# Attention output pass: when the PSUM accumulator is created and how the deferred weight-times-value steps bind their per-half state

A Trainium2 kernel in Tile, reviewed for correctness before it was run.

## The reference

~~~python
import math
import jax, jax.numpy as jnp
from jax import lax
import numpy as np
D_MODEL = 1024
BATCH = 1
SEQ = 1024
DEPTH = 1
SSM_D_INNER = D_MODEL
SSM_HEAD_DIM = 64
SSM_HEADS = SSM_D_INNER // SSM_HEAD_DIM
SSM_GROUPS = 4
SSM_STATE = 128
SSM_CONV = 4
SSM_CHUNK = 128
SSM_CONV_DIM = SSM_D_INNER + 2 * SSM_GROUPS * SSM_STATE
ATT_D = D_MODEL
ATT_HEAD_DIM = 64
ATT_HEADS = ATT_D // ATT_HEAD_DIM
ATT_BLOCK = 128
RMS_EPS = 1e-6
IN_SPLITS = (SSM_D_INNER, SSM_CONV_DIM, SSM_HEADS, ATT_D, ATT_D, ATT_D, ATT_HEADS, ATT_D, D_MODEL, D_MODEL)
IN_COLS = SSM_D_INNER + SSM_CONV_DIM + SSM_HEADS + 4 * ATT_D + ATT_HEADS + 2 * D_MODEL
kernel_name = 'hybrid_ssd_fox_gated_merge'
def _offsets(sizes):
    out, acc = [], 0
    for s in sizes[:-1]:
        acc += s
        out.append(acc)
    return out
def _rmsnorm(x, g):
    xf = x.astype(jnp.float32)
    y = xf * lax.rsqrt(jnp.mean(xf * xf, axis=-1, keepdims=True) + RMS_EPS) * g.astype(jnp.float32)
    return y.astype(x.dtype)
def _causal_dwconv(u, w, b):
    y = lax.conv_general_dilated(u, w[:, None, :].astype(u.dtype), window_strides=(1,),
                                 padding=((SSM_CONV - 1, 0),),
                                 dimension_numbers=('NWC', 'WIO', 'NWC'),
                                 feature_group_count=u.shape[-1])
    return y + b.astype(u.dtype)
def _ssd_chunked(xs, dt, a, b_mat, c_mat, d_skip):
    bsz, seqlen, n_heads, p = xs.shape
    g, n = b_mat.shape[2], b_mat.shape[3]
    r = n_heads // g
    nc = seqlen // SSM_CHUNK
    q = SSM_CHUNK
    xdt = (xs * dt[..., None]).reshape(bsz, nc, q, g, r, p)
    bc = b_mat.reshape(bsz, nc, q, g, n)
    cc = c_mat.reshape(bsz, nc, q, g, n)
    da_cs = jnp.cumsum((dt * a).reshape(bsz, nc, q, g, r), axis=2)
    causal = jnp.tril(jnp.ones((q, q), dtype=bool))
    seg = da_cs[:, :, :, None] - da_cs[:, :, None, :]
    decay = jnp.exp(jnp.where(causal[None, None, :, :, None, None], seg, -jnp.inf))
    cb = jnp.einsum('bclgn,bcsgn->bclsg', cc, bc)
    y_diag = jnp.einsum('bclsgr,bcsgrp->bclgrp', cb[..., None] * decay, xdt)
    to_end = jnp.exp(da_cs[:, :, -1:] - da_cs)
    states = jnp.einsum('bcsgn,bcsgrp->bcgrpn', bc, xdt * to_end[..., None])
    chunk_decay = jnp.exp(da_cs[:, :, -1])
    def step(carry, inp):
        st, dec = inp
        return carry * dec[..., None, None] + st, carry
    init = jnp.zeros((bsz, g, r, p, n), states.dtype)
    _, prev = lax.scan(step, init, (jnp.moveaxis(states, 1, 0), jnp.moveaxis(chunk_decay, 1, 0)))
    prev = jnp.moveaxis(prev, 0, 1)
    y_off = jnp.einsum('bclgn,bcgrpn->bclgrp', cc, prev) * jnp.exp(da_cs)[..., None]
    y = (y_diag + y_off).reshape(bsz, seqlen, n_heads, p)
    return y + xs * d_skip[:, None]
def _forgetting_attention(q, k, v, log_f):
    seqlen = q.shape[2]
    scale = ATT_HEAD_DIM ** -0.5
    fcum = jnp.cumsum(log_f, axis=-1)
    outs = []
    for blk in range(seqlen // ATT_BLOCK):
        q0, q1 = blk * ATT_BLOCK, (blk + 1) * ATT_BLOCK
        s = jnp.einsum('bhqd,bhkd->bhqk', q[:, :, q0:q1], k[:, :, :q1]).astype(jnp.float32) * scale
        s = s + fcum[:, :, q0:q1, None] - fcum[:, :, None, :q1]
        qpos = q0 + jnp.arange(ATT_BLOCK)
        kpos = jnp.arange(q1)
        s = jnp.where(kpos[None, :] <= qpos[:, None], s, -jnp.inf)
        prob = jax.nn.softmax(s, axis=-1)
        outs.append(jnp.einsum('bhqk,bhkd->bhqd', prob.astype(v.dtype), v[:, :, :q1]))
    return jnp.concatenate(outs, axis=2)
def _hybrid_layer(x, pre_g, w_in, conv_w, conv_b, dt_bias, a_log, d_skip, ssm_norm_g,
                  fgate_b, w_branch_ssm, w_branch_att, w_out, post_g):
    bsz, seqlen, _ = x.shape
    f32 = jnp.float32
    h = _rmsnorm(x, pre_g)
    proj = jnp.einsum('bld,de->ble', h, w_in)
    z_ssm, xbc, dt_raw, q, k, v, f_raw, z_att, g_ssm, g_att = jnp.split(proj, _offsets(IN_SPLITS), axis=-1)
    xbc = jax.nn.silu(_causal_dwconv(xbc, conv_w, conv_b))
    gn = SSM_GROUPS * SSM_STATE
    xs, b_ssm, c_ssm = jnp.split(xbc, [SSM_D_INNER, SSM_D_INNER + gn], axis=-1)
    dt = jax.nn.softplus(dt_raw.astype(f32) + dt_bias.astype(f32))
    a = -jnp.exp(a_log.astype(f32))
    y = _ssd_chunked(xs.astype(f32).reshape(bsz, seqlen, SSM_HEADS, SSM_HEAD_DIM), dt, a,
                     b_ssm.astype(f32).reshape(bsz, seqlen, SSM_GROUPS, SSM_STATE),
                     c_ssm.astype(f32).reshape(bsz, seqlen, SSM_GROUPS, SSM_STATE),
                     d_skip.astype(f32))
    yg = (y.reshape(bsz, seqlen, SSM_D_INNER) * jax.nn.silu(z_ssm.astype(f32)))
    yg = yg.reshape(bsz, seqlen, SSM_GROUPS, SSM_D_INNER // SSM_GROUPS)
    yg = yg * lax.rsqrt(jnp.mean(yg * yg, axis=-1, keepdims=True) + RMS_EPS)
    y_ssm = (yg.reshape(bsz, seqlen, SSM_D_INNER) * ssm_norm_g.astype(f32)).astype(x.dtype)
    def heads(t):
        return t.reshape(bsz, seqlen, ATT_HEADS, ATT_HEAD_DIM).transpose(0, 2, 1, 3)
    log_f = jax.nn.log_sigmoid(f_raw.astype(f32) + fgate_b.astype(f32)).transpose(0, 2, 1)
    o = _forgetting_attention(heads(q), heads(k), heads(v), log_f)
    o = o.transpose(0, 2, 1, 3).reshape(bsz, seqlen, ATT_D)
    y_att = (o.astype(f32) * jax.nn.silu(z_att.astype(f32))).astype(x.dtype)
    p_ssm = jnp.einsum('ble,ed->bld', y_ssm, w_branch_ssm)
    p_att = jnp.einsum('ble,ed->bld', y_att, w_branch_att)
    merged = jax.nn.sigmoid(g_ssm) * p_ssm + jax.nn.sigmoid(g_att) * p_att
    out = jnp.einsum('bld,de->ble', merged, w_out)
    return x + _rmsnorm(out, post_g)
def setup_inputs(seed: int = 0) -> dict:
    key = jax.random.key(seed)
    ks = jax.random.split(key, 16)
    f32 = jnp.float32
    nl = DEPTH
    nrm = jax.random.normal
    x = nrm(ks[0], (BATCH, SEQ, D_MODEL), f32)
    pre_norm_g = 1.0 + 0.05 * nrm(ks[1], (nl, D_MODEL), f32)
    w_in = nrm(ks[2], (nl, D_MODEL, IN_COLS), f32) * D_MODEL ** -0.5
    conv_w = nrm(ks[3], (nl, SSM_CONV, SSM_CONV_DIM), f32) * SSM_CONV ** -0.5
    conv_b = 0.02 * nrm(ks[4], (nl, SSM_CONV_DIM), f32)
    dt0 = jnp.exp(jax.random.uniform(ks[5], (nl, SSM_HEADS), f32, minval=math.log(1e-3), maxval=math.log(1e-1)))
    dt_bias = dt0 + jnp.log(-jnp.expm1(-dt0))
    a_log = jnp.log(jax.random.uniform(ks[6], (nl, SSM_HEADS), f32, minval=1.0, maxval=16.0))
    d_skip = 1.0 + 0.1 * nrm(ks[7], (nl, SSM_HEADS), f32)
    ssm_norm_g = 1.0 + 0.05 * nrm(ks[8], (nl, SSM_D_INNER), f32)
    fgate_b = jax.random.uniform(ks[9], (nl, ATT_HEADS), f32, minval=1.0, maxval=4.0)
    w_branch_ssm = nrm(ks[10], (nl, SSM_D_INNER, D_MODEL), f32) * SSM_D_INNER ** -0.5
    w_branch_att = nrm(ks[11], (nl, ATT_D, D_MODEL), f32) * ATT_D ** -0.5
    w_out = nrm(ks[12], (nl, D_MODEL, D_MODEL), f32) * D_MODEL ** -0.5
    post_norm_g = 1.0 + 0.05 * nrm(ks[13], (nl, D_MODEL), f32)
    return {'x': x, 'pre_norm_g': pre_norm_g, 'w_in': w_in, 'conv_w': conv_w, 'conv_b': conv_b,
            'dt_bias': dt_bias, 'a_log': a_log, 'd_skip': d_skip, 'ssm_norm_g': ssm_norm_g,
            'fgate_b': fgate_b, 'w_branch_ssm': w_branch_ssm, 'w_branch_att': w_branch_att,
            'w_out': w_out, 'post_norm_g': post_norm_g}
def reference(x, pre_norm_g, w_in, conv_w, conv_b, dt_bias, a_log, d_skip, ssm_norm_g,
              fgate_b, w_branch_ssm, w_branch_att, w_out, post_norm_g):
    for i in range(DEPTH):
        x = _hybrid_layer(x, pre_norm_g[i], w_in[i], conv_w[i], conv_b[i], dt_bias[i], a_log[i],
                          d_skip[i], ssm_norm_g[i], fgate_b[i], w_branch_ssm[i], w_branch_att[i],
                          w_out[i], post_norm_g[i])
    return x
_drawn_inputs = setup_inputs
def setup_inputs(seed=0):
    import zlib
    import numpy as np
    out = dict(_drawn_inputs(seed))
    spreads = {}
    factors = {'conv_b': 2.977}
    for name, (base, spread) in spreads.items():
        noise = np.random.default_rng([zlib.crc32(name.encode()), seed]).standard_normal(out[name].shape)
        drawn = base * np.exp(spread * noise) if base else spread * noise
        out[name] = __import__('jax').numpy.asarray(drawn.astype(out[name].dtype))
    for name, factor in factors.items():
        out[name] = (out[name] * factor).astype(out[name].dtype)
    return out
~~~

## The kernel before

This version read memory that it had not written, or went out of bounds:

~~~text
RuntimeError: Attempt to read data for psum tensor av_6615 (id: 251) accessed memory that's potentially conflicting with
  - av_6392 (line 796, id: 230)
~~~

Parts that the change does not touch are left out, as marked.

~~~python
import itertools
from contextlib import ExitStack
import concourse.bass as bass
from concourse import mybir
from concourse._compat import with_exitstack
from concourse.masks import make_identity
F32 = mybir.dt.float32
F32R = mybir.dt.float32r
BF16 = mybir.dt.bfloat16
AF = mybir.ActivationFunctionType
ALU = mybir.AluOpType
AX = mybir.AxisListType
PSUM = bass.MemoryType.PSUM
P = 128
T = 1024
D = 1024
NK = D // P
KH = NK // 2
NT = T // P
HALF = 512
NG = 4
HEADS = 16
EPS = 1e-6
NEG = -1.0e30
OFF_Z, OFF_X, OFF_DT = 0, 1024, 3072
OFF_B, OFF_C = 2048, 2560
OFF_Q, OFF_K, OFF_V, OFF_F = 3088, 4112, 5136, 6160
OFF_ZA, OFF_GS, OFF_GA = 6176, 7200, 8224
# ... lines 29 to 42 left out
_COLS = _unit_columns()
_UNIT = {key: i for i, key in enumerate(_COLS)}
def _interleave(main, main_cost, fill, fill_cost):
# ... lines 46 to 49 left out
    while any(live):
        w = 0 if done[0] / cost[0] <= done[1] / cost[1] else 1
        if not live[w]:
            w = 1 - w
        try:
# ... lines 55 to 67 left out
def hybrid_layer(ctx: ExitStack, tc, a, out):
    nc = tc.nc
    const = ctx.enter_context(tc.tile_pool(name="const", bufs=1))
    gp = ctx.enter_context(tc.tile_pool(name="gp", bufs=4))
    ident = const.tile([P, P], F32, name="ident")
    make_identity(nc, ident)
    onesr = const.tile([P, P], F32R, name="onesr")
    ones = onesr.bitcast(F32)
    nc.vector.memset(ones, 1.0)
    tri = const.tile([P, P], F32, name="tri")
    nc.gpsimd.affine_select(tri, ones, [[1, P]], ALU.is_ge, 0.0, base=0, channel_multiplier=-1)
    stri = const.tile([P, P], F32, name="stri")
    nc.gpsimd.affine_select(stri, ones, [[-1, P]], ALU.is_gt, 0.0, base=0, channel_multiplier=1)
    cst = const.tile([P, 128], F32, name="cst")
# ... lines 82 to 89 left out
    epst = const.tile([P, 1], F32, name="epst")
    nc.vector.memset(epst, EPS)
    warm = const.tile([P, 1], F32, name="warm")
    nc.scalar.activation(warm, epst, AF.Sqrt)
    eps4 = const.tile([P, 1], F32, name="eps4")
# ... lines 95 to 117 left out
    def small(name="th"):
        return gp.tile([P, HALF], F32, tag="th", name=name)
    nfcol = const.tile([P, NT, HEADS], F32, name="nfcol")
    phase_a = ExitStack()
    wp = phase_a.enter_context(tc.tile_pool(name="wp", bufs=1))
    pj = phase_a.enter_context(tc.tile_pool(name="pj", bufs=1, space=PSUM))
    second = ExitStack()
    pjx = second.enter_context(tc.tile_pool(name="pjx", bufs=1, space=PSUM, side="right"))
    xp = phase_a.enter_context(tc.tile_pool(name="xp", bufs=1))
    XOPS = ("b11", "b21", "-b22", "t1", "-t2", "t3", "t4")
    xop = {
        n: tuple(xp.tile([P, KH, HALF], F32R, name=f"x{i}{part}") for part in "hl") for i, n in enumerate(XOPS)
# ... lines 130 to 136 left out
    class Pair:
# ... lines 138 to 140 left out
        def load(self, names):
            for n in names:
                t = wp.tile([P, KH, P], F32, tag="raw", bufs=6, name="raw")
                nc.sync.dma_start(t, column_halves(self.keys[int(n[1]) - 1])[int(n[2]) - 1])
                self.raw[n] = t
        def split(self, which, src):
            op = wp.tile([P, 2, KH, P], F32R, tag="wop", bufs=4, name="wop")
# ... lines 148 to 150 left out
        def total(self, x, y):
            t = wp.tile([P, KH, P], F32, tag="sum", bufs=2, name="sum")
# ... lines 153 to 184 left out
        def keep(self, ps):
            s = wp.tile([P, HALF], F32, tag="s", bufs=3, name="s")
            nc.scalar.activation(s, ps, AF.Copy)
            return s
        def give(self, unit, ch, ps, s=None, how=None):
            dst, post = self.handlers[unit]
            d = dst(ch)
            if s is None:
# ... lines 193 to 200 left out
        def do(self, which):
            if which == 1:
                self.b = self.bank.tile([P, HALF], F32, tag="b", bufs=1, name="pb")
                yield from self.matmuls(self.b, 1, "b11", True)
                self.k1 = self.keep(self.b)
            elif which == 2:
                ps = pj.tile([P, HALF], F32, tag="d", bufs=1, name="pd")
# ... lines 208 to 212 left out
            elif which == 5:
                self.c = pj.tile([P, HALF], F32, tag="c", bufs=1, name="pc")
# ... lines 215 to 224 left out
    class Stream:
        def __init__(self, pairs, double):
            self.pairs = pairs
            self.steps = [(pairs[0], 1)]
            for n, (p, nxt) in enumerate(itertools.zip_longest(pairs, pairs[1:])):
                p.bank = pjx if n < double and n % 2 else pj
                early = [(nxt, 1)] if n + 1 < double else []
                late = [(nxt, 1)] if n + 1 >= double and nxt is not None else []
                self.steps += [(p, 2), (p, 6), (p, 5), (p, 7)] + early + [(p, 4), (p, 3)] + late
            self.at = 0
# ... lines 235 to 241 left out
        def after(self, halves, fn):
            self.waiting.append([halves, fn])
        def half(self):
            if self.run is None:
# ... lines 246 to 272 left out
        def until(self, pair):
            last = max(n for n, (p, _) in enumerate(self.steps) if p is pair)
            while self.at <= last:
                self.half()
        def beside(self, gen):
# ... lines 278 to 312 left out
    def dt_and_f():
        def rows(tag, bufs):
            t = sp.tile([P, 4, P], F32, tag=tag, bufs=bufs, name="rows")
            return t.rearrange("p a b -> p (a b)")[0:HEADS, :]
        pair = [
            sp.tile([P, 4, P], F32, tag="csb", bufs=2, name="t").rearrange("p a b -> p (a b)") for _ in range(2)
# ... lines 319 to 322 left out
        ea = sp.tile([P, HEADS], F32, name="ea")
        nc.scalar.activation(ea, alog, AF.Exp)
        pt = pp.tile([P, HALF], F32, tag="tr", bufs=2, name="pt_df")
        for c in range(NT):
            turn(
                pt[:, c * 32 : (c + 1) * 32], dft[c // 4][0:32, (c % 4) * P : (c % 4 + 1) * P], ident[0:32, 0:32]
            )
        nc.vector.tensor_copy(u, pt[:, 0 : NT * 32].rearrange("p (c h) -> p c h", c=NT))
        yield 2
        nc.vector.scalar_tensor_tensor(w, u, -1.0, u, ALU.mult, ALU.max)
# ... lines 333 to 357 left out
        pe_ = pp.tile([P, HALF], F32, tag="tr", bufs=2, name="pt_te")
# ... lines 359 to 364 left out
        for ch in range(2):
            csr = rows("m4", 2)
            pc = pp.tile([P, HALF], F32, tag="tr", bufs=2, name="pt_cs")
            for j in range(4):
# ... lines 369 to 371 left out
            yield 2
        fc = [rows("ce", 1), rows("csb", 2)]
        for ch in range(2):
            pf = pp.tile([P, HALF], F32, tag="tr", bufs=2, name="pt_f")
# ... lines 376 to 390 left out
        pt = pp.tile([P, HALF], F32, tag="tr", bufs=2, name="pt_nf")
        for c in range(NT):
            turn(
                pt[:, c * HEADS : (c + 1) * HEADS], fc[c // 4][:, c % 4 * P : c % 4 * P + P], ident[0:HEADS, 0:HEADS]
            )
        nc.scalar.activation(nfcol, pt[:, 0 : NT * HEADS].rearrange("p (c h) -> p c h", c=NT), AF.Copy, scale=-1.0)
        yield 2
    def conv(g, name, tile_idx):
        st = {"have": set()}
        def dst(ch):
            if "u" not in st:
                st["u"] = sp.tile([P, T + 4], F32, tag="u", bufs=2, name="u")
                nc.vector.memset(st["u"][:, 0:3], 0.0)
            return st["u"][:, 3 + ch * HALF : 3 + (ch + 1) * HALF]
        def chunk(ch):
            if name not in groups[g]:
                tag = name[0:2] if name[0] == "x" else name
                groups[g][name] = sp.tile([P, T], F32, tag=tag, bufs=2 if name[0] == "x" else 1, name=name)
# ... lines 409 to 428 left out
    def values(i):
# ... lines 430 to 433 left out
        def turned_values(ch):
            tr = pp.tile([P, HALF], F32, tag="tr", bufs=2, name="tr_v")
# ... lines 436 to 443 left out
    def ssd(g):
# ... lines 445 to 447 left out
        def first(c):
            cs = slice(c * P, (c + 1) * P)
            s = at[c]
            csb = s["csb"] = sp.tile([P, 4, P], F32, tag="csb", bufs=2, name="csb")
            nc.sync.dma_start(csb, cs_dram[hs, cs].unsqueeze(0).to_broadcast([P, 4, P]))
            tr = pp.tile([P, HALF], F32, tag="tr", bufs=2, name="tr")
# ... lines 454 to 458 left out
            xdt = s["xdt"] = sp.tile([P, 4, 64], F32, tag="xdt", bufs=2, name="xdt")
# ... lines 460 to 463 left out
            cbm = sp.tile([P, P], F32, tag="cbm", bufs=2, name="cbm")
            nc.vector.tensor_tensor(cbm, tr[:, 3 * P :], tri, ALU.mult)
            if c < NT - 1:
                bn = s["bn"] = sp.tile([P, P], F32, tag="bn", bufs=2, name="bn")
                nc.scalar.activation(bn, tr[:, 2 * P : 3 * P], AF.Copy)
            m4 = s["m4"] = sp.tile([P, 4, P], F32, tag="m4", bufs=2, name="m4")
# ... lines 470 to 475 left out
        def more(c):
            cs = slice(c * P, (c + 1) * P)
            s = at[c]
            if c > 0:
                ce = s["ce"] = sp.tile([P, 4, P], F32, tag="ce", bufs=1, name="ce")
                nc.scalar.activation(ce, s["csb"], AF.Exp)
                nc.gpsimd.tensor_tensor(ce, ce, ct[:, cs].unsqueeze(1).to_broadcast([P, 4, P]), ALU.mult)
            if c < NT - 1:
                xe = s["xe"] = sp.tile([P, 4, 64], F32, tag="xe", bufs=1, name="xe")
# ... lines 485 to 487 left out
        def second(c, prev, yps):
            s = at[c]
            new = None
            if c < NT - 1:
                st = pp.tile([P, 4, 64], F32, tag="st", bufs=1, name="st")
                mm(st, s["bn"], s["xe"], start=True, stop=True)
                new = sp.tile([P, 4, 64], F32, tag="prev", bufs=3, name="new")
# ... lines 495 to 522 left out
        for c in range(NT):
# ... lines 524 to 526 left out
            if c % 2 == 0:
                yps = pp.tile([P, 2, 2 * P], F32, tag="y", bufs=1, name="yps")
# ... lines 529 to 532 left out
    def gate_and_norm(g):
        xs = [groups[g][f"xs{j}"] for j in range(2)]
        for ch in range(2):
            sl = half(ch)
            sq = []
            for j in range(2):
# ... lines 539 to 541 left out
                nc.scalar.activation(z, xs[j][:, sl], AF.Square)
                sq.append(z)
            nc.vector.tensor_tensor(sq[0], sq[0], sq[1], ALU.add)
            sqp = [sp.tile([P, 4, P], F32, tag="m4", bufs=2, name="sqp") for _ in range(2)]
# ... lines 546 to 549 left out
            pv = pp.tile([P, HALF], F32, tag="tr", bufs=2, name="pv")
            for j in range(2):
                mm(pv, onesr, sqp[j], start=(j == 0), stop=(j == 1))
            row = sp.tile([P, 4, P], F32, tag="ce", bufs=1, name="row").rearrange("p a b -> p (a b)")[0:1, :]
            nc.scalar.activation(row, pv[0:1, :], AF.Identity, bias=eps4[0:1, :], scale=1.0 / 256.0)
            nc.sync.dma_start(r_dram[g : g + 1, sl], row)
        rc = sp.tile([P, NT], F32, tag="rc", bufs=1, name="rc")
# ... lines 557 to 590 left out
    with tc.tile_pool(name="pro", bufs=1, reuse_waits="tile", side="right") as pro, tc.tile_pool(
        name="prop", bufs=1, space=PSUM, reuse_waits="tile", side="right"
    ) as prop:
        wdf = pro.tile([P, NK, 32], F32, name="wdf")
        nc.scalar.dma_start(wdf, a["wdf"])
        ss = pro.tile([P, NT], F32, name="ss")
        rstd = pro.tile([P, NT], F32, name="rstd")
        low = pro.tile([P, NK, HALF], F32, name="low")
        df = [prop.tile([32, HALF], F32, name=f"df{n}") for n in range(2)]
        def tiles_of(hf):
            tiles = []
            for j in range(4):
                t = hf * 4 + j
                xt = pro.tile([P, D], F32, tag="xt", bufs=4, name="xt")
                nc.sync.dma_start(xt, a["x"][t * P : (t + 1) * P, :])
                sqt = pro.tile([P, D], BF16, tag="sqt", bufs=1, name="sqt")
                nc.scalar.activation(sqt, xt, AF.Square, accum_out=ss[:, t : t + 1])
                nc.scalar.activation(rstd[:, t : t + 1], ss[:, t : t + 1], AF.Sqrt, bias=epst, scale=1.0 / D)
                nc.vector.reciprocal(rstd[:, t : t + 1], rstd[:, t : t + 1])
                nc.vector.tensor_scalar(xt, xt, rstd[:, t : t + 1], None, ALU.mult)
                tiles.append(xt)
            return tiles
        def turned(tiles, k):
            pt = prop.tile([P, HALF], F32, tag="pt", bufs=2, name="pt")
            for j in range(4):
                turn(pt[:, j * P : (j + 1) * P], tiles[j][:, k * P : (k + 1) * P])
            return pt
        def put(name, j, src, sign=1.0):
            h, l = (p[:, j, :] for p in xop[name])
            nc.scalar.activation(h, src, AF.Copy, scale=sign)
            if sign == 1.0:
                nc.vector.tensor_tensor(l, src, h, ALU.subtract)
            else:
                nc.vector.scalar_tensor_tensor(l, src, sign, h, ALU.mult, ALU.subtract)
        tiles = tiles_of(0)
        stream = Stream(order + late, len(order))
        for k in range(NK):
            pt = turned(tiles, k)
            nc.vector.tensor_scalar(low[:, k, :], pt, preg[:, k : k + 1], None, ALU.mult)
            put("b11" if k < KH else "b21", k % KH, low[:, k, :])
            mm(df[0], wdf[:, k, :], low[:, k, :], start=(k == 0), stop=(k == NK - 1))
        tiles = tiles_of(1)
        stream.begin()
        for j in range(KH):
            hi2 = []
            for k in (j, j + KH):
                pt = turned(tiles, k)
                up = pro.tile([P, HALF], F32, tag="up", bufs=2, name="up")
                nc.scalar.activation(up, pt, AF.Copy, scale=preg[:, k : k + 1])
                mm(df[1], wdf[:, k, :], up, start=(k == 0), stop=(k == NK - 1))
                hi2.append(up)
            b11, b21, (b12, b22) = low[:, j, :], low[:, j + KH, :], hi2
            t1 = small()
            nc.vector.tensor_tensor(t1, b12, b11, ALU.subtract)
            put("t1", j, t1)
            t2 = small()
            nc.vector.tensor_tensor(t2, b22, t1, ALU.subtract)
            put("-t2", j, t2, -1.0)
            t3 = small()
            nc.vector.tensor_tensor(t3, b22, b12, ALU.subtract)
            put("t3", j, t3)
            nc.vector.tensor_tensor(t2, t2, b21, ALU.subtract)
            put("t4", j, t2)
            put("-b22", j, b22, -1.0)
            if j < 2:
                stream.halves(2)
        stream.halves(2)
        dft = [small("dft") for n in range(2)]
        for n in range(2):
            nc.scalar.activation(dft[n][0:32, :], df[n], AF.Identity, bias=bdf)
    with tc.tile_pool(name="ssm", bufs=1, reuse_waits="tile", side="right") as sp, tc.tile_pool(
        name="ssmp", bufs=1, space=PSUM, reuse_waits="tile", side="right"
    ) as pp:
        dtn = sp.tile([P, NT, 32], F32, name="dtn")
        da = sp.tile([P, NT, HEADS], F32, name="da")
        tend = sp.tile([P, NT, HEADS], F32, name="tend")
        cdec = sp.tile([P, NT, HEADS], F32, name="cdec")
        cscol = sp.tile([P, NT, HEADS], F32, name="cscol")
        norm = dt_and_f()
        for g in range(NG):
            stream.beside(norm)
            stream.until(by_group[g][2])
            stream.beside(ssd(g))
            stream.until(by_group[g][5])
            norm = gate_and_norm(g)
        stream.beside(norm)
    second.close()
    with tc.tile_pool(name="att", bufs=1, reuse_waits="tile", side="right") as ap, tc.tile_pool(
        name="attp", bufs=1, space=PSUM, reuse_waits="tile", side="right"
    ) as pp:
        rows = [slice(64 * e, 64 * e + 64) for e in range(2)]
        nones = ap.tile([P, P], F32R, name="nones")
        nc.vector.memset(nones.bitcast(F32), -1.0)
        nmr = []
        for h in range(2):
            nmr.append(ap.tile([P, HALF], F32R, name=f"nmr{h}"))
            nc.vector.memset(nmr[h].bitcast(F32), 0.0)
        def load(hp, h):
            o = {}
            for n, dram in (("kh", kh_dram), ("qh", qh_dram), ("kl", kl_dram), ("ql", ql_dram)):
                o[n] = ap.tile([P, HALF], F32R, tag=f"{n}{h}", name=n)
                nc.sync.dma_start(o[n].bitcast(F32), dram[hp, :, half(h)])
            return o
        def load_f(hp):
            fb = ap.tile([P, 2, T], F32, tag="fb", name="fb")
            nc.sync.dma_start(fb, f_dram[2 * hp : 2 * hp + 2, :].unsqueeze(0).to_broadcast([P, 2, T]))
            return fb
        def to_rows(cols, n, dst, after):
            tp = pp.tile([P, HALF], F32, tag="s", bufs=4, name="tp")
            turn(tp[0:n, 0:P], cols)
            st = ap.tile([16, P], F32, tag="st", bufs=2, name="st")
            nc.scalar.activation(st[0:n, :], tp[0:n, 0:P], AF.Copy)
            nc.sync.dma_start(dst, st[0:n, :])
            after()
        waiting = []
        def flush():
            for fn in waiting:
                fn()
            waiting.clear()
        def scores(hp, qk, fb, av_of):
            nm = [ap.tile([P, 2, NT], F32, tag=f"nm{h}", bufs=2, name="nm") for h in range(2)]
            sm = [ap.tile([P, 2, NT], F32, tag=f"sm{h}", bufs=2, name="sm") for h in range(2)]
            nr = [ap.tile([P, 2, 4], F32R, tag=f"nr{h}", bufs=2, name="nr") for h in range(2)]
            dd = ap.tile([P, 2, 2, NT], F32, tag="dd", bufs=2, name="dd")
            def unit(i, h):
                c0, c1 = h * HALF, min((h + 1) * HALF, (i + 1) * P)
                w = c1 - c0
                isl = slice(i % 4 * P, i % 4 * P + P)
                q, k = qk[i // 4], qk[h]
                if h == i // 4:
                    gsl = slice(i * P, (i + 1) * P)
                    nc.gpsimd.affine_select(
                        fb[:, :, gsl], fb[:, :, gsl], [[0, 2], [-1, P]], ALU.is_ge, -NEG, base=0, channel_multiplier=1
                    )
                s = [pp.tile([P, HALF], F32, tag="s", bufs=4, name="s") for e in range(2)]
                for m, (x, y) in enumerate((("qh", "kh"), ("qh", "kl"), ("ql", "kh"))):
                    for e in range(2):
                        mm(s[e][:, 0:w], q[x][rows[e], isl], k[y][rows[e], 0:w], start=(m == 0), stop=(m == 2))
                sf = ap.tile([P, 2, HALF], F32, tag="p", bufs=3, name="sf")
                for e in range(2):
                    nc.vector.tensor_tensor_reduce(
                        sf[:, e, 0:w], s[e][:, 0:w], fb[:, e, c0:c1], 1.0, 3.0e38, ALU.add, ALU.min,
                        nm[h][:, e, i : i + 1],
                    )
                for e in range(2):
                    nc.scalar.activation(
                        sf[:, e, 0:w], sf[:, e, 0:w], AF.Exp, scale=-1.0, bias=nm[h][:, e, i : i + 1],
                        accum_out=sm[h][:, e, i : i + 1],
                    )
            def settle(r):
                sl = slice(4 * r, 4 * r + 4)
                hs = range(r + 1)
                if r == 1:
                    nc.vector.tensor_tensor(nr[1], nm[0][:, :, sl], nm[1][:, :, sl], ALU.min)
                else:
                    nc.vector.tensor_copy(nr[0], nm[0][:, :, sl])
                for h in hs:
                    nc.vector.tensor_tensor(dd[:, h, :, sl], nr[r].bitcast(F32), nm[h][:, :, sl], ALU.subtract)
                    nc.scalar.activation(dd[:, h, :, sl], dd[:, h, :, sl], AF.Exp)
                    nc.vector.tensor_tensor(sm[h][:, :, sl], sm[h][:, :, sl], dd[:, h, :, sl], ALU.mult)
                if r == 1:
                    nc.vector.tensor_tensor(sm[0][:, :, sl], sm[0][:, :, sl], sm[1][:, :, sl], ALU.add)
            def send(r):
                def there():
                    for e in range(2):
                        nc.sync.dma_start(nmr[r][64 * e : 64 * e + 1, :].bitcast(F32), st_dram[hp, e : e + 1, half(r)])
                to_rows(
                    nr[r].bitcast(F32).rearrange("p e i -> p (e i)"), 8,
                    st_dram[hp, 0:2, half(r)].rearrange("e (i p) -> e i p", p=P), there,
                )
            def sums():
                nc.vector.tensor_scalar(sm[0], sm[0], 2.0, None, ALU.mult)
                nc.vector.reciprocal(sm[0], sm[0])
            def send_sums():
                to_rows(
                    sm[0].rearrange("p e i -> p (e i)"), 16,
                    st_dram[hp, 2:4, :].rearrange("e (i p) -> e i p", p=P), lambda: None,
                )
            unit(7, 1)
            unit(6, 1)
            yield 2
            flush()
            unit(5, 1)
            unit(4, 1)
            yield 1
            unit(7, 0)
            unit(6, 0)
            yield 2
            unit(5, 0)
            unit(4, 0)
            settle(1)
            yield 2
            unit(3, 0)
            unit(2, 0)
            yield 2
            send(1)
            unit(1, 0)
            unit(0, 0)
            settle(0)
            sums()
            waiting.append(lambda: send(0))
            waiting.append(send_sums)
            yield 2
        def outputs(hp, qk, v, more):
            for h in (1, 0):
                av = pp.tile([P, HALF], F32, tag="av", bufs=1, name="av")
                last = 4 * h + 3
                q = qk[h]
                def unit(b):
                    k = qk[b // 4]
                    bsl = slice(b % 4 * P, b % 4 * P + P)
                    o = max(b * P - h * HALF, 0)
                    w = HALF - o
                    s = [pp.tile([P, HALF], F32, tag="s", bufs=4, name="sT") for e in range(2)]
                    for m, (x, y) in enumerate((("kh", "qh"), ("kl", "qh"), ("kh", "ql"))):
                        for e in range(2):
                            mm(s[e][:, 0:w], k[x][rows[e], bsl], q[y][rows[e], o:], start=(m == 0), stop=False)
                    for e in range(2):
                        mm(s[e][:, 0:w], nones[rows[e], :], nmr[h][rows[e], o:], start=False, stop=True)
                    pt = ap.tile([P, 2, HALF], F32, tag="p", bufs=3, name="pt")
                    for e in range(2):
                        nc.scalar.activation(
                            pt[:, e, 0:w], s[e][:, 0:w], AF.Exp, scale=-1.0,
                            bias=nfcol[:, b, 2 * hp + e : 2 * hp + e + 1],
                        )
                    if b >= 4 * h:
                        nc.gpsimd.affine_select(
                            pt[:, :, 0:P], pt[:, :, 0:P], [[0, 2], [1, P]], ALU.is_ge, 0.0, base=0,
                            channel_multiplier=-1,
                        )
                    def weigh():
                        for e in range(2):
                            mm(
                                av[rows[e], o:], v[:, b, rows[e]], pt[:, e, 0:w],
                                start=(b == 0), stop=(b == last), skip_group_check=True,
                            )
                    return weigh
                def done(h=h, av=av):
                    sl = half(h)
                    z = small()
                    nc.sync.dma_start(z, za_dram[hp, :, sl])
                    rb = small()
                    for e in range(2):
                        nc.sync.dma_start(rb[rows[e], :], st_dram[hp, 2 + e : 3 + e, sl].to_broadcast([64, HALF]))
                    nc.gpsimd.tensor_tensor(z, z, rb, ALU.mult)
                    nc.vector.tensor_tensor(z, av, z, ALU.mult)
                    nc.sync.dma_start(ya_dram[hp, :, sl], z)
                for b in range(0, last + 1, 2):
                    flush()
                    waiting.append(unit(b))
                    waiting.append(unit(b + 1))
                    if b + 2 > last:
                        waiting.append(done)
                        more(h)
                    yield 2
        def load_v(hp):
            v = ap.tile([P, NT, P], F32, tag="v", name="v")
            nc.sync.dma_start(v, v_dram[hp])
            return v
        qk = {(0, h): load(0, h) for h in (1, 0)}
        fb = load_f(0)
        for hp in range(NK):
            if hp == NK - 1:
                pass
            for n, room in enumerate(scores(hp, [qk[hp, 0], qk[hp, 1]], fb, None)):
                if n == 1:
                    v = load_v(hp)
                stream.halves(room)
            if hp + 1 < NK:
                fb = load_f(hp + 1)
            def more(h):
                if hp + 1 < NK:
                    qk[hp + 1, h] = load(hp + 1, h)
            if hp + 1 < NK:
                stream.beside(outputs(hp, [qk[hp, 0], qk[hp, 1]], v, more))
        while stream.half():
            pass
        phase_a.close()
        wq = ctx.enter_context(tc.tile_pool(name="wq", bufs=2))
        pmm = ctx.enter_context(tc.tile_pool(name="pmm", bufs=2, space=PSUM))
        def load_split(src, shape):
            raw = wq.tile(shape, F32, tag="raw", name="raw")
            nc.sync.dma_start(raw, src)
            wh = wq.tile(shape, F32R, tag="wh", bufs=3, name="wh")
            nc.scalar.activation(wh, raw, AF.Copy)
            wl = wq.tile(shape, F32R, tag="wl", bufs=3, name="wl")
            nc.vector.tensor_tensor(wl, raw, wh, ALU.subtract)
            return wh, wl
        def product(src, xh, xl, evac):
            wh, wl = load_split(src, [P, NK, P])
            for ch in range(2):
                sl = half(ch)
                ps = pmm.tile([P, HALF], F32, tag="mm", name="ps_in")
                for k in range(NK):
                    mm(ps, wh[:, k, :], xh[k][:, sl], start=(k == 0), stop=False)
                    mm(ps, wh[:, k, :], xl[k][:, sl], start=False, stop=False)
                    mm(ps, wl[:, k, :], xh[k][:, sl], start=False, stop=(k == NK - 1))
                evac(ch, sl, ps)
                yield 5.2
        def split_rows(pool, dram, name):
            yh = [pool.tile([P, T], F32R, name=f"{name}h{i}") for i in range(NK)]
            yl = [pool.tile([P, T], F32R, name=f"{name}l{i}") for i in range(NK)]
            def go():
                for i in range(NK):
                    raw = wq.tile([P, T], F32, tag="raw", name="raw_y")
                    nc.sync.dma_start(raw, dram[i])
                    nc.scalar.activation(yh[i], raw, AF.Copy)
                    nc.vector.tensor_tensor(yl[i], raw, yh[i], ALU.subtract)
                    yield 1.2
            return yh, yl, go()
        brs = ExitStack()
        bs = brs.enter_context(tc.tile_pool(name="brs", bufs=1, reuse_waits="tile"))
        ysh, ysl, go = split_rows(bs, ys_dram, "ys")
        def ssm_product(i):
            def evac(ch, sl, ps):
                g = small()
                nc.sync.dma_start(g, gs_dram[i, :, sl])
                nc.vector.scalar_tensor_tensor(g, g, 1.0, ps, ALU.add, ALU.mult)
                nc.sync.dma_start(ms_dram[i, :, sl], g)
            return product(a["wbs"][i], ysh, ysl, evac)
        for _ in outputs(hp, [qk[hp, 0], qk[hp, 1]], v, more):
            for _ in range(2):
                next(go, None)
        flush()
        _run(go)
        _run(ssm_product(0))
    for i in range(1, 6):
        _run(ssm_product(i))
    with tc.tile_pool(name="brb", bufs=1, reuse_waits="tile", side="right") as bp:
        yh, yl, go = split_rows(bp, ya_dram, "ya")
        _interleave(_chain(*(ssm_product(i) for i in (6, 7))), 21.0, go, 10.0)
        brs.close()
        big = ctx.enter_context(tc.tile_pool(name="big", bufs=1, reuse_waits="tile"))
        mh = big.tile([P, NK, T], F32R, name="mh")
        ml = big.tile([P, NK, T], F32R, name="ml")
        for i in range(NK):
            def evac(ch, sl, ps, i=i):
                msr = small("msr")
                nc.sync.dma_start(msr, ms_dram[i, :, sl])
                m = small("m")
                nc.sync.dma_start(m, ga_dram[i, :, sl])
                nc.vector.scalar_tensor_tensor(m, m, 1.0, ps, ALU.add, ALU.mult)
                nc.vector.tensor_tensor(m, m, msr, ALU.add)
                nc.scalar.activation(mh[:, i, sl], m, AF.Copy)
                nc.vector.tensor_tensor(ml[:, i, sl], m, mh[:, i, sl], ALU.subtract)
            _run(product(a["wba"][i], yh, yl, evac))
    with tc.tile_pool(name="fin", bufs=1, reuse_waits="tile", side="right") as fp, tc.tile_pool(
        name="finp", bufs=6, space=PSUM, reuse_waits="tile", side="right"
    ) as pp:
        wo = [load_split(a["wo"][k * P : (k + 1) * P, :], [P, D]) for k in range(3)]
        woh = fp.tile([P, NK - 3, D], F32R, name="woh")
        wol = fp.tile([P, NK - 3, D], F32R, name="wol")
        for k in range(3, NK):
            raw = wq.tile([P, D], F32, tag="raw", name="raw")
            nc.sync.dma_start(raw, a["wo"][k * P : (k + 1) * P, :])
            nc.scalar.activation(woh[:, k - 3, :], raw, AF.Copy)
            nc.vector.tensor_tensor(wol[:, k - 3, :], raw, woh[:, k - 3, :], ALU.subtract)
            wo.append((woh[:, k - 3, :], wol[:, k - 3, :]))
        postg = fp.tile([P, D], F32, name="postg")
        nc.gpsimd.dma_start(postg, a["postg"])
        def out_mm(po, t, k, chs=(0, 1)):
            tsl = slice(t * P, (t + 1) * P)
            wh, wl = wo[k]
            for ch in chs:
                sl = half(ch)
                mm(po[ch], mh[:, k, tsl], wh[:, sl], start=(k == 0), stop=False)
                mm(po[ch], mh[:, k, tsl], wl[:, sl], start=False, stop=False)
                mm(po[ch], ml[:, k, tsl], wh[:, sl], start=False, stop=(k == NK - 1))
        def finish(po, t):
            tsl = slice(t * P, (t + 1) * P)
            xr = fp.tile([P, D], F32, tag="xr", bufs=2, name="xr")
            nc.gpsimd.dma_start(xr, a["x"][tsl, :])
            ot = fp.tile([P, D], F32, tag="ot", bufs=3, name="ot")
            sq = fp.tile([P, HALF], F32, tag="sq", bufs=2, name="sq")
            ssq = fp.tile([P, 2], F32, tag="ssq", bufs=2, name="ssq")
            for ch in range(2):
                sl = half(ch)
                nc.scalar.activation(sq, po[ch], AF.Square, accum_out=ssq[:, ch : ch + 1])
                nc.vector.tensor_tensor(ot[:, sl], po[ch], postg[:, sl], ALU.mult)
            r = ssq[:, 0:1]
            nc.vector.tensor_tensor(r, r, ssq[:, 1:2], ALU.add)
            nc.scalar.activation(r, r, AF.Sqrt, bias=eps4, scale=1.0 / D)
            nc.vector.reciprocal(r, r)
            for ch in range(2):
                sl = half(ch)
                nc.vector.scalar_tensor_tensor(ot[:, sl], ot[:, sl], r, xr[:, sl], ALU.mult, ALU.add)
                (nc.sync, nc.scalar)[ch].dma_start(out[tsl, sl], ot[:, sl])
        def out_tiles():
            return [pp.tile([P, HALF], F32, tag="po", name="po") for _ in range(2)]
        pos = [out_tiles() for t in range(3)]
        for k in range(NK):
            for t in range(3):
                out_mm(pos[t], t, k)
        for t in range(3):
            finish(pos[t], t)
        for t in range(3, NT):
            po = out_tiles()
            for ch in range(2):
                for k in range(NK):
                    out_mm(po, t, k, (ch,))
            finish(po, t)
def _layout(inp):
    import numpy as np
    f = {k: np.asarray(v) for k, v in inp.items()}
    w_in = f["w_in"][0].reshape(NK, P, -1)
    r = {"x": f["x"][0]}
    r["wu"] = np.stack([w_in[:, :, c : c + P].transpose(1, 0, 2) for c in _COLS.values()])
    wv = w_in[:, :, OFF_V : OFF_V + D].reshape(2, 4, P, 4, 2 * P)
    r["wv"] = wv.transpose(3, 0, 2, 1, 4)
    r["wdf"] = np.concatenate(
        [w_in[:, :, OFF_DT : OFF_DT + HEADS], w_in[:, :, OFF_F : OFF_F + HEADS]], axis=2
    ).transpose(1, 0, 2)
    cst = np.zeros((P, 128), np.float32)
    cst[:, 0:64] = f["conv_w"][0].reshape(4, 16, P).transpose(2, 1, 0).reshape(P, 64)
    cst[:, 64:80] = f["conv_b"][0].reshape(16, P).T
    cst[:, 80:88] = f["pre_norm_g"][0].reshape(NK, P).T
    cst[:, 88:96] = f["ssm_norm_g"][0].reshape(NK, P).T
    cst[:, 96:104] = np.repeat(f["d_skip"][0], 64).reshape(NK, P).T
    cst[:, 104:120] = f["a_log"][0]
    cst[0:16, 120] = f["dt_bias"][0]
    cst[16:32, 120] = f["fgate_b"][0]
    r["cst"] = cst
    r["postg"] = np.broadcast_to(f["post_norm_g"][0], (P, D))
    for key, name in (("wbs", "w_branch_ssm"), ("wba", "w_branch_att")):
        r[key] = f[name][0].reshape(NK, P, NK, P).transpose(2, 1, 0, 3)
    r["wo"] = f["w_out"][0]
    return {k: np.ascontiguousarray(v) for k, v in r.items()}
def kernel(**inputs):
    import concourse.bacc as bacc
    import concourse.tile as tile
    from concourse.bass_utils import run_bass_kernel_spmd
    arrays = _layout(inputs)
    nc = bacc.Bacc("TRN2", target_bir_lowering=False, num_devices=1)
    aps = {
        k: nc.dram_tensor(f"in_{k}", v.shape, mybir.dt.from_np(v.dtype), kind="ExternalInput").ap()
        for k, v in arrays.items()
    }
    o = nc.dram_tensor("out_0_dram", (T, D), F32, kind="ExternalOutput").ap()
    with tile.TileContext(nc, schedule_with_timeline_sim=True) as tc:
        hybrid_layer(tc, aps, o)
    r = run_bass_kernel_spmd(nc, [{f"in_{k}": v for k, v in arrays.items()}], core_ids=[0])
    return r.results[0]["out_0_dram"].reshape(1, T, D)
~~~

## The change

The output pass of the forgetting attention defers its probability-times-value matmuls by one step through the shared `waiting` list, so that TensorE has score matmuls to run while ScalarE computes the exponentials. The change makes each deferred step carry the state of its own half (`h`, `last`, `q` and the accumulator holder) as default arguments. It also creates the accumulator at the first deferred matmul of that half, after the previous half's `done` has been emitted. One PSUM bank under tag `av` is then meant to serve all halves of all head pairs in turn.

~~~diff
--- before.py
+++ after.py
@@ -792,12 +792,11 @@
             waiting.append(send_sums)
             yield 2
         def outputs(hp, qk, v, more):
             for h in (1, 0):
-                av = pp.tile([P, HALF], F32, tag="av", bufs=1, name="av")
                 last = 4 * h + 3
-                q = qk[h]
-                def unit(b):
+                av = []
+                def unit(b, h=h, last=last, q=qk[h], av=av):
                     k = qk[b // 4]
                     bsl = slice(b % 4 * P, b % 4 * P + P)
                     o = max(b * P - h * HALF, 0)
                     w = HALF - o
@@ -818,11 +817,13 @@
                             pt[:, :, 0:P], pt[:, :, 0:P], [[0, 2], [1, P]], ALU.is_ge, 0.0, base=0,
                             channel_multiplier=-1,
                         )
                     def weigh():
+                        if not av:
+                            av.append(pp.tile([P, HALF], F32, tag="av", bufs=1, name="av"))
                         for e in range(2):
                             mm(
-                                av[rows[e], o:], v[:, b, rows[e]], pt[:, e, 0:w],
+                                av[0][rows[e], o:], v[:, b, rows[e]], pt[:, e, 0:w],
                                 start=(b == 0), stop=(b == last), skip_group_check=True,
                             )
                     return weigh
                 def done(h=h, av=av):
@@ -832,9 +833,9 @@
                     rb = small()
                     for e in range(2):
                         nc.sync.dma_start(rb[rows[e], :], st_dram[hp, 2 + e : 3 + e, sl].to_broadcast([64, HALF]))
                     nc.gpsimd.tensor_tensor(z, z, rb, ALU.mult)
-                    nc.vector.tensor_tensor(z, av, z, ALU.mult)
+                    nc.vector.tensor_tensor(z, av[0], z, ALU.mult)
                     nc.sync.dma_start(ya_dram[hp, :, sl], z)
                 for b in range(0, last + 1, 2):
                     flush()
                     waiting.append(unit(b))
~~~

## The check

The check is the build for the chip, then a run in the instruction-level simulator with its race detector on. The run must end, and the outputs must be finite and agree with the reference within bounds. The ways it can end:

A. it passes
B. a data race: two accesses to the same memory (SBUF, PSUM or DRAM) that nothing orders, a PSUM bank conflict among them
C. a semaphore race: a wait that different increments can meet, or an increment or clear that is not ordered with a wait and can change what the wait sees
D. deadlock or hang: instructions wait on each other for ever, whether the build finds the cycle, the simulator stops, or the run times out
E. NaN or inf turns up in an output or on the way
F. wrong values: finite, but they differ from the reference by more than the check allows
G. a read of memory that was never written or still holds another tile's data, or an access out of bounds
H. the build refuses the kernel: no space, an operand or instruction that the hardware rules do not allow, or a check of the builder such as low-precision accumulation
I. the chip stops the program with an error

## The review, before the run

**Old failure.** `weigh` took `av` and `last` from the generator's scope. The steps for b=6,7 of h=1 sit in `waiting` and run in the first `flush()` of the h=0 trip. By then `av` named the new tile and `last` was 3. They therefore accumulated with `start=False` into a tile whose bytes still belonged to the old one, which matches the message. Only those two steps were affected. The h=0 leftovers (b=2,3) run after the generator ends, when its variables still hold the h=0 values.

**Accumulator `av`, bufs=1 (least trust).** The emission order for one head pair is now:
- h=1, flush at b=2: weigh 0,1 create tile A. Flushes at b=4 and b=6: weigh 2 to 5.
- h=0, flush at b=0: weigh 6,7 write A, then `done(h=1)` reads A.
- h=0, flush at b=2: weigh 0,1 create tile B.
- Next `scores`, after its first `yield 2`: weigh 2,3 write B, then `done(h=0)` reads B.

Every access to A is emitted before B's first write, so the single slot passes on cleanly. `if not av` tests the list bound to that half, so there is one tile per half. `done` holds the same list and always runs after it is filled. `av[0][rows[e], o:]` and the plain `av[0]` in the multiply index the list first, then the tile.

**Accumulation flags.** For b=0, `o = max(0 - h*HALF, 0) = 0`, so the starting matmul covers all 512 columns. e=0 and e=1 write partitions 0-63 and 64-127. The Trainium skill's PSUM page says a starting matmul clears bits only in the bank's quadrants that it writes, so the two groups do not clear each other. `stop` lands on b=7 or b=3 through the bound `last`.

**Last head pair.** `outputs` runs inside the `att` block beside `go`, and `flush()` follows, so weigh 2,3 and `done` are emitted while `pp` is still the attention pool.

**Slots of tag `p`, bufs=3.** On entering `scores(hp+1)`, two `pt` tiles are pending. `sf` of unit (7,1) takes the third slot. `sf` of (6,1) takes that slot again after its Exp, which needs nothing emitted later. Inside `outputs`, the flush precedes each new pair of units. No cycle.

**Tag `s`, bufs=4.** Two units use four banks, and the next user comes after their reads. PSUM: 4 + 1 banks here plus `b`, `c`, `d` of `pj` make 8; `pmm` opens after `phase_a.close()`.

**`v`, `qk`, `fb`.** `load_v` runs at n == 1, after the flush that emits the last reads of the old `v`. `more(1)` reloads half-1 operands after all h=1 score matmuls, and h=0 needs only `qk[0]`. `fb` is masked in place, but blocks go in descending order, so no later read needs an overwritten part.

**`nmr` and `st_dram`.** `send(1)` precedes the h=1 units. `send(0)` and `send_sums` run in the first flush of `outputs`, before any h=0 unit and before `done` reads rows 2 and 3.

**`za_dram`.** `done(h=1)` of pair 0 comes after 11 + 8 = 19 halves of the stream. Seven steps at two halves give 14 halves per unit pair. If the gate units take turns with the others, pairs 0, 2, 4 and 6 need 14, 56, 98 and 140 halves against 19, 65, 111 and 157. The `late` order is not shown, and this change does not touch it.

**Numerics.** `nr` is rounded once; both the sums and the `nones` product use that value. Unmasked entries above the diagonal can grow to roughly e^50 before `affine_select`, which is finite in fp32. The 2.0 in `sums` fits the `1 + tanh` form of the gates. `sm[1]` columns 0 to 3 are never read.

**Remaining risk.** The earlier run stopped in the attention phase, so later code in this version is unproven, and some helpers are not shown.

A 79%, B 3%, C 1%, D 4%, E 2%, F 4%, G 5%, H 1%, I 1%

Forecast: A.

## The result

The version passed the check. It also gave the right result on a Trainium2 chip.

## Why

**The accumulator and its deferred writers.** The earlier run decides this place. Before the change, `weigh` read `av` and `last` from the generator, while the steps for b=6 and b=7 of h=1 waited in `waiting` until the first `flush()` of the h=0 trip.

Counting from the diff header, the message's line 796 is the removed `av = pp.tile([P, HALF], F32, tag="av", bufs=1, name="av")`. Its two names are both `av` tiles. That fits a step of h=1 accumulating with `start=False` into the h=0 tile, whose bytes nothing had yet written under that name.

Now `def unit(b, h=h, last=last, q=qk[h], av=av):` binds one list per half. `weigh` reaches `unit`'s own `av`, so b=6 and b=7 write the h=1 tile.

**One slot for all halves.** In the last trip of h=1 (b=6), `waiting` receives weigh 6, weigh 7 and `done`, in that order. The first `flush()` of h=0 emits them in that order. The next tile is created and first written only one flush later, by weigh 0.

The last read of the old tile, `nc.vector.tensor_tensor(z, av[0], z, ALU.mult)`, thus stands in the code before the first write of the new one. The slot's holder needs nothing from the tile that waits for it. The h=0 half ends the same way in the next `scores`, or in the `flush()` after the loop for the last head pair.

**Accumulation.** The first deferred step of each half has b=0, so `o` is 0 and the starting matmul writes all 512 columns. Later blocks with `o > 0` only add to columns already written. The two starts, e=0 and e=1, lie on partitions 0-63 and 64-127. By the Trainium skill's PSUM page, a starting matmul clears the bits of its bank only in the 32-partition quadrants it writes, so neither clears the other.

**Banks.** Tag `s` takes four and `av` one. The shown tags `b`, `c` and `d` of `pj` take three, eight in all. `pmm` opens after `phase_a.close()`.

**Small slips, not run.** Leaving `av` out of the defaults would bring the late binding back. Leaving out `last` would give b=7 `stop=(b == 3)`, so the h=1 group would never be marked as ended. Queuing `done` before the two weigh steps would read an unfinished sum. A second `av` buffer would ask for a ninth bank. Visiting blocks from the last to the first would add to columns with no started sum.

`h` and `q` are used only while `unit` itself runs, within its own trip, so their binding is a precaution.

**What is not settled.** The change does two things at once: it binds the holder, and it creates the tile late. A tile takes its slot at its first write, so binding alone would probably have been enough, with the tile still created at the top of each half. No run separates the two. The tool message does not name the reading instruction either. The interplay of `stream` with the loads from `za_dram` depends on lines left out; the pass shows only that it held here.

## On a chip

The PSUM page of the Trainium skill says that two groups clearing each other's bits give wrong numbers without an error on the chip, and that the hardware does not arbitrate bank collisions. A simulator pass therefore leaves open whether its account of zero regions and timing matches the silicon. For this version the correct result on a Trainium2 chip shows that no such difference spoiled the output for the inputs that were run.

## The review in hindsight

The forecast was right. The deciding step was the emission list for one head pair, above all "h=0, flush at b=0: weigh 6,7 write A, then `done(h=1)` reads A", followed by "weigh 0,1 create tile B" a flush later. The paragraph on the old failure explained the earlier message, and the list showed that the single slot changes hands without a wait in both directions.

One omission is real though harmless. The review did not separate binding the holder from creating the tile late, so a reader cannot tell which of the two the order needs.

The `za_dram` paragraph counts halves against the stream without most of the body of `Stream.half`. The review marked the missing order itself, and that paragraph did not decide the letter.

## What to carry to other kernels

When a closure is queued and run in a later loop trip, list every name it reads and check which trip's value it will see when it runs. Bind the tile and the loop limits to the trip that queued it, as the change here did after a failed run. Then write out the emission order: with one buffer, the last read of the old tile must need nothing that waits for the first write of the new one. For PSUM, also check that the first step of each group that shares no bank and quadrant with another open group starts it in the bank and in every quadrant that later steps add to.
